# A change to a kernel

A Trainium2 kernel in raw Bass. Each change is traced through the code before it is run; then its result is given, and at the end why.

## The inputs

From the reference program:

~~~python
D_MODEL = 1024
BATCH = 1
SEQ = 256
DEPTH = 2
N_A_LAYERS = DEPTH // 2
N_B_LAYERS = DEPTH - N_A_LAYERS
LRU_WIDTH = D_MODEL
LRU_HEADS = 8
LRU_BLOCK = LRU_WIDTH // LRU_HEADS
CONV_WIDTH = 4
LRU_C = 8.0
ATTN_HEADS = 16
ATTN_HEAD_DIM = 64
ATTN_WIDTH = ATTN_HEADS * ATTN_HEAD_DIM
Q_BLOCK = 128
PEER_HEADS = 8
PEER_NKEYS = 128
PEER_EXPERTS = PEER_NKEYS * PEER_NKEYS
PEER_TOPK = 16
PEER_QDIM = 256
PEER_HALF = PEER_QDIM // 2
PEER_CHUNK = 128
PLE_DIM = 256
EPS = 1e-6
DEPTH_2 = 1
D_ATTN = D_MODEL // 2
HEAD_DIM_A = 64
N_HEADS_A = D_ATTN // HEAD_DIM_A
DILATED_PAIRS = ((128, 1), (512, 4), (2048, 16))
D_REC = D_MODEL - D_ATTN
HGRN_EXPAND = 128
N_HEADS_R = D_REC // HGRN_EXPAND
HEAD_DIM_R = D_REC // N_HEADS_R
HGRN_CHUNK = 32
D_FORGET = N_HEADS_R * HGRN_EXPAND
D_IN = 3 * D_ATTN + 2 * D_FORGET + 2 * D_REC
N_EXPERTS = 32
TOP_K = 4
D_FF = D_MODEL
SWIGLU_LIMIT = 7.0
SWIGLU_ALPHA = 1.702
MOE_BLOCK = 128
_drawn_inputs = setup_inputs
def setup_inputs(seed=0):
    out = dict(first_inputs(seed))
    for name, value in second_inputs(seed + 1).items():
        if name != "x":
            out[name + "_2"] = value
    return out
def setup_inputs(seed=0):
    import zlib
    import numpy as np
    out = dict(_drawn_inputs(seed))
    spreads = {}
    factors = {'a_b_r': 5.425,
     'a_b_i': 5.209,
     'norm_ffn': 2.799,
     'norm_ple': 4.641,
     'hgrn_lb_2': 3.028,
     'hgrn_norm_w_2': 2.674,
     'g_post_ffn_2': 3.97,
     'b_router_2': 2.669,
     'b_gu_2': 8.0,
     'b_down_2': 8.0}
    for name, (base, spread) in spreads.items():
        noise = np.random.default_rng([zlib.crc32(name.encode()), seed]).standard_normal(out[name].shape)
        drawn = base * np.exp(spread * noise) if base else spread * noise
        out[name] = __import__('jax').numpy.asarray(drawn.astype(out[name].dtype))
    for name, factor in factors.items():
        out[name] = (out[name] * factor).astype(out[name].dtype)
    return out
~~~

## The kernel

This version passes the check below. Parts that the changes do not touch are left out, as marked.

~~~python
from contextlib import ExitStack
import numpy as np
import concourse.bass as bass
from concourse import mybir
F32 = mybir.dt.float32
F32R = mybir.dt.float32r
U32 = mybir.dt.uint32
I32 = mybir.dt.int32
ALU = mybir.AluOpType
ACT = mybir.ActivationFunctionType
AX = mybir.AxisListType
P = 128
T = 256
TT = T // P
D = 1024
KC = D // P
EPS = 1e-6
HEADS = 16
PH = 8
NK = 128
TOPK = 16
E2 = 32
DIL_HEADS = 8
REC_HEADS = 4
CHUNK = 32
RING = 2
UNIT = 512
UNITS = 8
PARTS = 3
SLOT = 4096
NEG = -3.0e38
SC = 0.125
STREAM = (
# ... lines 34 to 40 left out
    ("moe", 6, ("D", "D", "D", "DAAA", "A", "A")),
)
BLOCK_TILES = 9
def stream_plan():
    first, ends, engine, nth, unit = {}, [], [], [], {}
    count = {"A": 0, "D": 0, "-": 0}
    for stage, slots, who in STREAM:
        first[stage] = len(ends)
        if stage.startswith(("peer_u", "peer_v")):
            unit[stage] = UNITS * 32 * len(unit)
        for s in range(slots):
            for e in (who[s] if isinstance(who, tuple) else who):
                count[e] += 1
                engine.append(e)
                nth.append(count[e])
            ends.append(len(engine))
    return first, ends, engine, nth, unit
VECS = ("norm_mix0", "norm_mix1", "kv_norm", "norm_ffn0", "norm_ffn1", "norm_ple0", "norm_ple1", "final_norm",
# ... lines 59 to 61 left out
V = {n: i for i, n in enumerate(VECS)}
C_MASK, C_TRI, C_ONES, C_NEG, C_CNT, C_REC, C_RESET = 0, 384, 512, 640, 1024, 1408, 1536
C_IOTA32, C_END = 1792, 1824
def constant_tables():
    k = np.arange(P)[:, None]
    q = np.arange(P)[None, :]
    one = np.ones((P, P), np.float32)
    strict = (k < q).astype(np.float32)
    mask = np.concatenate([strict, one, strict], 1)
    tri = (k > q).astype(np.float32)
    def count(q0, k0):
        d = (q0 + k) - (k0 + q)
        n = ((d >= 0) & (d <= 128)).astype(np.float32)
        n += ((d >= 0) & (d % 4 == 0) & (d <= 512))
        n += ((d >= 0) & (d % 16 == 0) & (d <= 2048))
        return n.astype(np.float32)
    cnt = np.concatenate([count(0, 0), count(128, 0), count(128, 128)], 1)
    neg = np.where(cnt > 0, 0.0, -1e30).astype(np.float32)
    rec = ((k // CHUNK == q // CHUNK) & (k <= q)).astype(np.float32)
    reset = np.tile((np.arange(T) % CHUNK != 0).astype(np.float32), (P, 1))
    iota = np.tile(np.arange(32, dtype=np.float32), (P, 1))
    small = np.concatenate([np.eye(P, dtype=np.float32), np.tile(np.arange(P, dtype=np.float32), (P, 1))], 1)
    late = np.concatenate([mask, tri, one, neg, cnt, rec, reset, iota], 1)
    assert late.shape[1] == C_END
    return small, late
def build(nc, d):
    FIRST, ENDS, TILE_ENGINE, TILE_NTH, FIRST_UNIT = stream_plan()
    SPLIT = {FIRST[k] + s: FIRST_UNIT[k] + UNITS * s for k in FIRST_UNIT for s in range(32)}
    def tile0(stage):
        s = FIRST[stage]
        return ENDS[s - 1] if s else 0
    with ExitStack() as ctx:
        def sb(name, shape, dt=F32):
            return ctx.enter_context(nc.sbuf_tensor(name, shape, dt))
        def sem(name):
            return ctx.enter_context(nc.semaphore(name))
        ring = sb("ring", [P, RING, SLOT])
        big = sb("big", [P, 32768])
        def region(at, *shape):
            n = int(np.prod(shape))
            v = big[:, at:at + n]
            if len(shape) == 2:
                return v.rearrange("p (a b) -> p a b", a=shape[0])
            if len(shape) == 3:
                return v.rearrange("p (a b c) -> p a b c", a=shape[0], b=shape[1])
            return v
# ... lines 108 to 115 left out
        ident = small[:, 0:P]
        iota = small[:, P:2 * P]
# ... lines 118 to 137 left out
        psum = ctx.enter_context(nc.psum_tensor("psum", [P, 8, 512], F32))
        def V8(name):
            return vecs[:, V[name], :]
        hs = region(0, TT, D)
# ... lines 142 to 165 left out
        late = region(12288, C_END)
# ... lines 167 to 200 left out
        bgu = region(4096, 2 * E2, 16)
        bdn = region(5120, D)
        wr = region(6144, KC, E2)
        br = region(6400, E2)
        rank = region(6464, TT, 66)
        G2 = region(6600, TT, 66)
        member = region(6740, TT, E2)
        G = region(6820, TT, E2)
        logit = region(6890, TT, E2)
        gT = region(6960, T)
        tk = region(7220, 64)
        tki = region(7290, 16).bitcast(U32)
        most = region(7310, E2)
        blocks = region(7350, 1).bitcast(I32)
        actT = region(8192, KC, P)
        xgT = region(9216, KC, P)
        S = region(10240, TT, P)
        SG = region(10496, TT, P)
        SGT = region(10752, T)
        Y = region(11008, D)
        xg = region(14336, 2, 2, P)
        sgm = region(14848, 2, 2, P)
        lin = region(15360, 2, 2, P)
        row2 = region(16384, D)
        acc = region(18432, TT, D)
        loaded = [sem(f"half_loaded{i}") for i in range(2 * RING)]
        half_done = sem("half_done")
# ... lines 228 to 232 left out
        tile_done = sem("tile_done")
        act_took = sem("act_took")
        dve_took = sem("dve_took")
# ... lines 236 to 260 left out
        moe_loaded, logits_done, gexp2_in, gexp2_out, g_ready, gT_done, gT_ready, bd_done, act_ready, sig_ready = [
            sem(f"moe_{n}") for n in ("loaded", "logits", "exp_in", "exp_out", "gates", "gates_turned", "gatesT",
                                      "bias_out", "act", "sigmoid")]
        blocks_ready, first_S, gather0_done, gather0_taken, S_ready, moe_done = [sem(f"moe_{n}") for n in (
            "blocks", "first_onehot", "gather0_done", "gather0_taken", "onehot", "done")]
        member_ready, ranks_done = sem("moe_member"), sem("moe_ranks")
# ... lines 267 to 269 left out
        def _(sp):
            sp.dma_start(h[:], d["x"][0].rearrange("(a p) d -> p a d", p=P)).then_inc(x_loaded, 16)
            def half(n, f, src, words=SLOT):
                at = f * words // 2
                sp.dma_start(ring[:, n % RING, at:at + words // 2], src[:, at:at + words // 2]).then_inc(
                    loaded[2 * (n % RING) + f], 16)
            def load(n, src, words=SLOT):
                b = n - RING
                for f in range(2):
                    if b in SPLIT:
                        sp.wait_ge(part_room, SPLIT[b] + UNITS // 2 * (f + 1) + PARTS - 1)
                    elif b >= 0 and f == 0:
                        sp.wait_ge(tile_done, ENDS[b])
                    half(n, f, src, words)
            def plain(stage, w):
                for s in range(w.shape[0]):
                    load(FIRST[stage] + s, w[s])
# ... lines 287 to 313 left out
            n0 = FIRST["moe"]
            w = d["moe"]
            for s in range(RING):
                load(n0 + s, w[0, s])
            sp.wait_ge(blocks_ready, 1)
            n = sp.value_load(blocks[0:1, 0:1], min_val=E2, max_val=2 * E2)
            def turn_of(s, i, src):
                sp.wait_ge(half_done, i * 6 + (s + 7))
                half(n0 + s, 0, src)
                sp.wait_ge(tile_done, i * BLOCK_TILES + ENDS[n0 + s])
                half(n0 + s, 1, src)
            with sp.Fori(0, n - 1) as i:
                for s in range(4):
                    turn_of(s, i, w[i % E2, s + 2])
                for s in range(4, 6):
                    turn_of(s, i, w[(i + 1) % E2, s - 4])
            for s in range(4):
                turn_of(s, n - 1, w[E2 - 1, s + 2])
# ... lines 332 to 335 left out
        def _(pe):
            def slot_in(n, extra=0, halves=(0, 1)):
                for f in halves:
                    pe.wait_ge(loaded[2 * (n % RING) + f], extra + 16 * (n // RING + 1))
                return ring[:, n % RING, :]
# ... lines 341 to 365 left out
            def turn(i, src=hs):
                pe.wait_ge(hs_ready, 2 * (i + 1))
                for b in range(4):
                    for k in range(2):
                        for t in range(TT):
                            c = (2 * b + k) * P
                            mm = pe.transpose(psum[:, 4 + b, k * T + t * P:k * T + (t + 1) * P],
                                              src[:, t, c:c + P], ident)
                    mm.then_inc(turned, 1)
# ... lines 375 to 381 left out
            pe.sem_inc(half_done, 6)
# ... lines 383 to 540 left out
            def spread(i):
                pe.wait_ge(diag_ready, i + 1)
                for k in range(KC):
                    mm = pe.matmul(psum[:, 4 + k // 4, (k % 4) * P:(k % 4 + 1) * P], late[:, C_ONES:C_ONES + P],
                                   diag[:, k, :], start=True, stop=True)
                mm.then_inc(row_done, 1)
# ... lines 547 to 643 left out
            pe.wait_ge(moe_loaded, 80)
# ... lines 645 to 656 left out
            pe.matmul(psum[:, 3, 2 * E2:3 * E2], ones, member[:, 0], start=True, stop=False)
            pe.matmul(psum[:, 3, 2 * E2:3 * E2], ones, member[:, 1], start=False, stop=True).then_inc(ranks_done, 1)
# ... lines 659 to 661 left out
            def gather(bank):
                for k in range(KC):
                    for t in range(TT):
                        mm = pe.matmul(psum[:, bank(k // 4), (k % 4) * P:(k % 4 + 1) * P], hs[:, t, k * P:(k + 1) * P],
                                       S[:, t, :], start=(t == 0), stop=(t == TT - 1))
                    if k % 4 == 3:
                        yield mm
            pe.wait_ge(first_S, 1)
            for mm in gather(lambda b: 5 + b):
                mm.then_inc(gather0_done, 1)
            pe.wait_ge(gather0_taken, 2)
# ... lines 673 to 676 left out
            def scatter(stop):
                for t in range(TT):
                    for c in range(2):
                        mm = pe.matmul(psum[:, 4 + 2 * t + c, :], SGT[:, t * P:(t + 1) * P], Y[:, c * 512:(c + 1) * 512],
                                       start=False, stop=stop, skip_group_check=True)
                return mm
            n0, m0 = FIRST["moe"], tile0("moe")
            n = pe.value_load(blocks[0:1, 0:1], min_val=E2, max_val=2 * E2)
            with pe.Fori(0, n) as i:
                def free(m):
                    j = m - m0
                    if j < 3:
                        pe.wait_ge(act_took, i * 5 + (TILE_NTH[m + 6] - 5))
                    elif TILE_ENGINE[m - 3] == "A":
                        pe.wait_ge(act_took, i * 5 + TILE_NTH[m - 3])
                    else:
                        pe.wait_ge(dve_took, i * 4 + TILE_NTH[m - 3])
                for s in range(4):
                    free(m0 + s)
                    for f in range(4):
                        if f % 2 == 0:
                            w = slot_in(n0 + s, i * 48, (f // 2,)).rearrange("p (g k f) -> p g k f", g=4, k=KC)
                        for k in range(KC):
                            mm = pe.matmul(psum[:, (m0 + s) % 3, f * P:(f + 1) * P], w[:, f, k, :],
                                           xgT[:, k, :], start=(k == 0), stop=(k == KC - 1))
                        if f == 1:
                            mm.then_inc(half_done, 1)
                    mm.then_inc(tile_done, 1)
                    if s == 0:
                        pe.wait_ge(act_took, i * 5 + (TILE_NTH[m0 + 8] - 5))
                        scatter(False)
                pe.wait_ge(S_ready, i + 1)
                free(m0 + 4)
                for t in range(TT):
                    mm = pe.transpose(psum[:, (m0 + 4) % 3, t * P:(t + 1) * P], SG[:, t, :], ident)
                mm.then_inc(tile_done, 1)
                free(m0 + 5)
                free(m0 + 6)
                for mm in gather(lambda b: (m0 + 5 + b) % 3):
                    mm.then_inc(tile_done, 1)
                pe.wait_ge(act_ready, i * 4 + 4)
                for s in range(4, 6):
                    m = m0 + 3 + s
                    free(m)
                    for k in range(KC):
                        if k % 4 == 0:
                            w = slot_in(n0 + s, i * 48, (k // 4,)).rearrange("p (k f) -> p k f", k=KC)
                        mm = pe.matmul(psum[:, m % 3, :], actT[:, k, :], w[:, k, :], start=(k == 0), stop=(k == KC - 1))
                        if k == 3:
                            mm.then_inc(half_done, 1)
                    mm.then_inc(tile_done, 1)
            pe.wait_ge(act_took, n * 5 + (TILE_NTH[m0 + 8] - 5))
# ... lines 729 to 731 left out
        def _(act):
            act.dma_start(small[:], d["small"]).then_inc(small_loaded, 16)
            act.dma_start(vecs[:], d["vecs"]).then_inc(small_loaded, 16)
            def tile_in(m, plus=0):
                act.wait_ge(tile_done, plus + (m + 1))
                return psum[:, m % 3, :]
            def root(i):
                act.wait_ge(var_ready, i + 1)
                act.activation(std[:], ms[:], ACT.Sqrt).then_inc(std_ready, 1)
            def two(x):
                return x.rearrange("p (a b) -> p a b", a=2)
# ... lines 743 to 916 left out
            for b in range(2):
                act.wait_ge(gather0_done, b + 1)
                act.activation(xgT[:, 4 * b:4 * b + 4, :], psum[:, 5 + b, :].rearrange("p (a b) -> p a b", a=4),
                               ACT.Copy).then_inc(gather0_taken, 1)
            m = tile0("moe")
            act.wait_ge(blocks_ready, 1)
            n = act.value_load(blocks[0:1, 0:1], min_val=E2, max_val=2 * E2)
            with act.Fori(0, n) as i:
                for s in range(4):
                    act.wait_ge(dve_took, i * 4 + TILE_NTH[m + s])
                    act.activation(sgm[:, s % 2], xg[:, s % 2], ACT.Sigmoid, scale=1.702).then_inc(sig_ready, 1)
                act.activation(SGT, tile_in(m + 4, i * BLOCK_TILES)[:, 0:T], ACT.Copy).then_inc(act_took, 1)
                for b in range(2):
                    act.activation(xgT[:, 4 * b:4 * b + 4, :],
                                   tile_in(m + 5 + b, i * BLOCK_TILES).rearrange("p (a b) -> p a b", a=4),
                                   ACT.Copy).then_inc(act_took, 1)
                for c in range(2):
                    act.activation(Y[:, c * 512:(c + 1) * 512], tile_in(m + 7 + c, i * BLOCK_TILES),
                                   ACT.Copy).then_inc(act_took, 1)
            root(10)
        @block.vector
        def _(dve):
            def tile_in(m, plus=0):
                dve.wait_ge(tile_done, plus + (m + 1))
                return psum[:, m % 3, :]
            def two(x):
                return x.rearrange("p (a b) -> p a b", a=2)
            def wide(v, n):
                return v.unsqueeze(2).to_broadcast([P, v.shape[1], n])
# ... lines 946 to 1248 left out
            def spread(i, vec, row=row):
                for k in range(KC):
                    j = dve.tensor_scalar(diag[:, k, :], ident, vec[:, k:k + 1], None, ALU.mult)
                j.then_inc(diag_ready, 1)
                dve.wait_ge(row_done, i + 1)
                dve.tensor_copy(row.rearrange("p (a b) -> p a b", a=2), psum[:, 4:6, :])
                dve.drain()
# ... lines 1256 to 1389 left out
            m = tile0("mix_out")
# ... lines 1391 to 1441 left out
            dve.drain()
# ... lines 1443 to 1455 left out
            dve.memset(rank[:, :, 2 * E2:66], -1.0)
            dve.memset(G2[:, :, 2 * E2:66], 0.0)
            for t in range(TT):
                dve.scalar_tensor_tensor(rank[:, t, 0:E2], ranks[:, t, :], 1.0, member[:, t, :], ALU.add, ALU.mult)
                dve.tensor_copy(G2[:, t, 0:E2], G[:, t, :])
                dve.tensor_copy(G2[:, t, E2:2 * E2], G[:, t, :])
            dve.tensor_reduce(most[:, 0:1], psum[:, 3, 2 * E2:3 * E2], AX.X, ALU.max)
            dve.drain()
            for t in range(TT):
                dve.tensor_scalar(rank[:, t, 0:E2], rank[:, t, 0:E2], -1.0, None, ALU.add)
            dve.tensor_scalar(most[:, 1:2], most[:, 0:1], P + 0.5, float(E2), ALU.is_gt, ALU.mult)
            dve.drain()
            for t in range(TT):
                dve.tensor_scalar(rank[:, t, E2:2 * E2], rank[:, t, 0:E2], -float(P), None, ALU.add)
            dve.tensor_scalar(most[:, 2:3], most[:, 1:2], float(E2), None, ALU.add)
            dve.drain()
            dve.tensor_copy(blocks, most[:, 2:3])
            for t in range(TT):
                dve.tensor_scalar(S[:, t, :], iota, rank[:, t, 0:1], None, ALU.is_equal)
            dve.wait_ge(gT_done, 1)
            dve.tensor_copy(gT[0:E2, :], psum[0:E2, 4, 0:T])
            dve.drain().then_inc(first_S, 1)
            dve.drain().then_inc(blocks_ready, 1)
            m = tile0("moe")
            rflat, gflat = (v.rearrange("p a b -> p (a b)") for v in (rank, G2))
            bflat = bgu.rearrange("p a b -> p (a b)")
            n = dve.value_load(blocks[0:1, 0:1], min_val=E2, max_val=2 * E2)
            with dve.Fori(0, n) as i:
                for s in range(4):
                    x = tile_in(m + s, i * BLOCK_TILES)
                    for f in range(2):
                        dve.tensor_scalar(xg[:, s % 2, f, :], x[:, f * P:(f + 1) * P],
                                          bflat[:, bass.ds(i * 16 + (2 * s + f), 1)], 7.0, ALU.add, ALU.min)
                    for f in range(2):
                        j = dve.tensor_scalar(lin[:, s % 2, f, :], x[:, (2 + f) * P:(3 + f) * P],
                                              bflat[:, bass.ds(i * 16 + (8 + 2 * s + f), 1)], 7.0, ALU.add, ALU.min)
                    j.then_inc(dve_took, 1)
                    dve.drain()
                    if s == 0:
                        for t in range(TT):
                            dve.tensor_scalar(S[:, t, :], iota, rflat[:, bass.ds(i + (t * 66 + 1), 1)], None, ALU.is_equal)
                            dve.tensor_scalar(SG[:, t, :], iota, rflat[:, bass.ds(i + t * 66, 1)],
                                              gflat[:, bass.ds(i + t * 66, 1)], ALU.is_equal, ALU.mult)
                        dve.drain().then_inc(S_ready, 1)
                    dve.tensor_scalar(lin[:, s % 2], lin[:, s % 2], -7.0, 1.0, ALU.max, ALU.add)
                    dve.drain()
                    dve.tensor_tensor(lin[:, s % 2], lin[:, s % 2], xg[:, s % 2], ALU.mult)
                    dve.drain()
                    dve.wait_ge(sig_ready, i * 4 + (s + 1))
                    dve.tensor_tensor(actT[:, 2 * s:2 * s + 2, :], lin[:, s % 2], sgm[:, s % 2], ALU.mult).then_inc(act_ready, 1)
# ... lines 1506 to 1513 left out
        def _(pool):
# ... lines 1515 to 1520 left out
            def lows(stage, start, end):
                n0, u0 = FIRST[stage], FIRST_UNIT[stage]
                rounds = (end - start) // 48
                with pool.Fori(0, rounds) as it:
                    for j in range(start, start + 48):
                        low(u0 + j, n0 + j // UNITS, j % UNITS, it)
                for j in range(start + 48 * rounds, end):
                    low(u0 + j, n0 + j // UNITS, j % UNITS)
# ... lines 1529 to 1532 left out
                def distances(b, at):
                    pool.tensor_tensor(away[:, b], iota.unsqueeze(1).to_broadcast([P, 4, P]),
                                       scratch[:, bass.ds(at, 4)].unsqueeze(2).to_broadcast([P, 4, P]),
                                       ALU.subtract).then_inc(away_ready, 1)
# ... lines 1537 to 1544 left out
            for i in range(2):
                pool.dma_start(bgu[:, i * E2:(i + 1) * E2], d["bgu"]).then_inc(moe_loaded, 16)
# ... lines 1547 to 1549 left out
def _columns(w, width=512):
    k, n = w.shape
    return np.ascontiguousarray(
        w.reshape(k // P, P, n // width, width).transpose(2, 1, 0, 3)).reshape(n // width, P, k // P * width)
def _vec(v):
    return v.reshape(-1, 8, P).transpose(2, 0, 1)
def kernel(**inputs):
# ... lines 1557 to 1587 left out
    moe = np.empty((E2, 6, P, SLOT), np.float32)
    moe[:, 0:4] = a["w_gu_2"][0].reshape(E2, KC, P, 2, 4, 2, P).transpose(0, 4, 2, 3, 5, 1, 6).reshape(E2, 4, P, SLOT)
    moe[:, 4:6] = a["w_down_2"][0].reshape(E2, KC, P, 2, 512).transpose(0, 3, 2, 1, 4).reshape(E2, 2, P, SLOT)
    out["moe"] = moe
    out["bgu"] = np.ascontiguousarray(a["b_gu_2"][0].reshape(E2, 16, P).transpose(2, 0, 1))
# ... lines 1593 to 1596 left out
    d = {k: nc.dram_tensor(f"in_{k}", v.shape, F32, kind="ExternalInput").ap() for k, v in out.items()}
    d["out"] = nc.dram_tensor("out_0", (1, T, D), F32, kind="ExternalOutput").ap()
# ... lines 1599 to 1602 left out
~~~

## The check

Each version is built for the chip and then run in the instruction-level simulator with its race detector on. The run must end, and the outputs must be finite and agree with the reference within bounds. A version can fail by a data race, a semaphore race, a deadlock, NaN or inf, wrong values, a read of memory that it has not written, or a refusal by the build. The simulator fills memory that was never written with NaN and refuses most reads of bytes that still belong to an earlier tile. The race detector takes semaphore waits and drains, with what follows from them, as order. Queue order serves between TensorE's matmuls and transposes, except in the row-tile case below; on another engine it does not order a compute instruction's write after an earlier compute instruction's read, whatever the distance. It also counts as data races, when nothing orders them, two engines on one PSUM bank and 32-partition quadrant, reads included; two matmuls from different row tiles of one tiling mode into one bank and quadrant; and two Pool instructions in which different Q7 cores both read or both write the same 16 partitions, the cores being counted from each operand's start partition. A wait on an engine's compute instruction covers its earlier compute instructions. Most reads of SBUF or PSUM bytes last written under another tensor's name are refused, padding included.

## Change 1, to the kernel above

~~~diff
--- before.py
+++ after.py
@@ -38,9 +38,10 @@
     ("peer_q1", 4, "AA"), ("peer_keys1", 1, "A" * 8), ("peer_u1", 32, "AA"), ("peer_v1", 32, "--"),
     ("ple_gate1", 2, "AA"), ("ple_proj1", 1, "DDDD"),
     ("ada", 12, "D"), ("mix_in", 7, ("AA", "AA", "AA", "DD", "AA", "AA", "DD")), ("mix_out", 2, "DD"),
-    ("moe", 6, ("D", "D", "D", "DAAA", "A", "A")),
 )
-BLOCK_TILES = 9
+CAP = 64
+BLOCKS = E2 + T * 4 // CAP
+HALVES = 12
 def stream_plan():
     first, ends, engine, nth, unit = {}, [], [], [], {}
     count = {"A": 0, "D": 0, "-": 0}
@@ -61,7 +62,7 @@
         "ada0", "ada1", "ada2", "ada3", "ada4", "ada5")
 V = {n: i for i, n in enumerate(VECS)}
 C_MASK, C_TRI, C_ONES, C_NEG, C_CNT, C_REC, C_RESET = 0, 384, 512, 640, 1024, 1408, 1536
-C_IOTA32, C_END = 1792, 1824
+C_IOTA32, C_ECOL, C_END = 1792, 1824, 1832
 def constant_tables():
     k = np.arange(P)[:, None]
     q = np.arange(P)[None, :]
@@ -81,7 +82,8 @@
     reset = np.tile((np.arange(T) % CHUNK != 0).astype(np.float32), (P, 1))
     iota = np.tile(np.arange(32, dtype=np.float32), (P, 1))
     small = np.concatenate([np.eye(P, dtype=np.float32), np.tile(np.arange(P, dtype=np.float32), (P, 1))], 1)
-    late = np.concatenate([mask, tri, one, neg, cnt, rec, reset, iota], 1)
+    ecol = np.tile(np.arange(P, dtype=np.float32)[:, None], (1, 8))
+    late = np.concatenate([mask, tri, one, neg, cnt, rec, reset, iota, ecol], 1)
     assert late.shape[1] == C_END
     return small, late
 def build(nc, d):
@@ -198,33 +200,43 @@
         blast = region(31744, 4, 8)
         decay = region(31776, 4, 8)
         ysb = region(18432, TT, D)
-        bgu = region(4096, 2 * E2, 16)
-        bdn = region(5120, D)
-        wr = region(6144, KC, E2)
-        br = region(6400, E2)
-        rank = region(6464, TT, 66)
-        G2 = region(6600, TT, 66)
-        member = region(6740, TT, E2)
-        G = region(6820, TT, E2)
-        logit = region(6890, TT, E2)
-        gT = region(6960, T)
-        tk = region(7220, 64)
-        tki = region(7290, 16).bitcast(U32)
-        most = region(7310, E2)
-        blocks = region(7350, 1).bitcast(I32)
-        actT = region(8192, KC, P)
-        xgT = region(9216, KC, P)
-        S = region(10240, TT, P)
-        SG = region(10496, TT, P)
-        SGT = region(10752, T)
-        Y = region(11008, D)
-        xg = region(14336, 2, 2, P)
-        sgm = region(14848, 2, 2, P)
-        lin = region(15360, 2, 2, P)
+        wring = [ring[:, r // 2, (r % 2) * 2048:(r % 2 + 1) * 2048] for r in range(4)] + [
+            region(at, 2048) for at in (22528, 24576, 26624, 28672, 30720, 4096, 6144, 8192)]
+        bdn = region(10240, D)
+        wr = region(11264, KC, E2)
+        br = region(11520, E2)
+        rank = region(11552, TT, E2)
+        member = region(11616, TT, E2)
+        G = region(11680, TT, E2)
+        logit = region(11744, TT, E2)
+        tk = region(11808, 64)
+        tki = region(11872, 16).bitcast(U32)
+        nb = region(11888, BLOCKS)
+        nth = region(11936, BLOCKS)
+        rs = region(11984, BLOCKS)
+        sel = region(12032, BLOCKS)
+        rankB = region(12080, TT, BLOCKS)
+        blocks = region(12176, 1).bitcast(I32)
+        cell = region(12177, 1).bitcast(I32)
+        experts_of = region(12184, 64).bitcast(I32)
+        S = region(14144, TT, CAP)
+        E = region(14272, CAP)
+        bgu = region(14336, 2 * D)
         row2 = region(16384, D)
-        acc = region(18432, TT, D)
+        Y = region(16384, 512)
+        SGT = region(16896, T)
+        SG = region(17152, TT, 2, CAP)
+        xgT = region(17408, KC, CAP)
+        actT = region(17920, 4, P)
+        g1 = region(18432, 512)
+        sig = region(18944, 512)
+        lin = region(19456, 512)
+        act_sb = region(19968, 512)
+        rankT = region(20480, T)
+        gT = region(20736, T)
+        GB = region(20992, TT, BLOCKS)
+        acc = region(22528, TT, D)
         loaded = [sem(f"half_loaded{i}") for i in range(2 * RING)]
-        half_done = sem("half_done")
         hi_ready = sem("hi_ready")
         lo_ready, pool_lo_ready = sem("lo_ready"), sem("pool_lo_ready")
         part_room = sem("part_room")
@@ -261,8 +273,15 @@
         moe_loaded, logits_done, gexp2_in, gexp2_out, g_ready, gT_done, gT_ready, bd_done, act_ready, sig_ready = [
             sem(f"moe_{n}") for n in ("loaded", "logits", "exp_in", "exp_out", "gates", "gates_turned", "gatesT",
                                       "bias_out", "act", "sigmoid")]
-        blocks_ready, first_S, gather0_done, gather0_taken, S_ready, moe_done = [sem(f"moe_{n}") for n in (
-            "blocks", "first_onehot", "gather0_done", "gather0_taken", "onehot", "done")]
+        w_loaded = [sem(f"moe_w{i}") for i in range(HALVES)]
+        w_free, cell_ready, cell_taken, first_ready = [sem(f"moe_{n}") for n in (
+            "w_free", "expert_ready", "expert_taken", "first_onehot")]
+        nb_ready, start_done, sel_ready, table_done, bgu_zero = [sem(f"moe_{n}") for n in (
+            "nblocks", "starts", "selection", "table", "bias_zero")]
+        gate_up_done, gate_taken, gather_done, x_taken, S_ready, SG_ready, E_ready = [sem(f"moe_{n}") for n in (
+            "gate_up", "gate_taken", "gather_done", "x_taken", "onehot", "gates_onehot", "bias_onehot")]
+        turn_done, actT_taken, actT_taken2, sgt_done, sgt_taken, out_taken, moe_done = [sem(f"moe_{n}") for n in (
+            "act_turned", "act_taken", "act_taken2", "sg_turned", "sg_taken", "out_taken", "done")]
         member_ready, ranks_done = sem("moe_member"), sem("moe_ranks")
         y_ready, out_stored = sem("y_ready"), sem("out_stored")
         block = ctx.enter_context(nc.Block())
@@ -311,24 +330,23 @@
             plain("ada", d["ada"])
             plain("mix_in", d["mix_in"])
             plain("mix_out", d["mix_out"])
-            n0 = FIRST["moe"]
             w = d["moe"]
-            for s in range(RING):
-                load(n0 + s, w[0, s])
-            sp.wait_ge(blocks_ready, 1)
-            n = sp.value_load(blocks[0:1, 0:1], min_val=E2, max_val=2 * E2)
-            def turn_of(s, i, src):
-                sp.wait_ge(half_done, i * 6 + (s + 7))
-                half(n0 + s, 0, src)
-                sp.wait_ge(tile_done, i * BLOCK_TILES + ENDS[n0 + s])
-                half(n0 + s, 1, src)
+            sp.wait_ge(tile_done, ENDS[FIRST["mix_out"]])
+            for r in range(2):
+                sp.dma_start(wring[r], w[0, r]).then_inc(w_loaded[r], 16)
+            sp.wait_ge(tile_done, ENDS[FIRST["mix_out"] + 1])
+            for r in range(2, HALVES):
+                sp.dma_start(wring[r], w[0, r]).then_inc(w_loaded[r], 16)
+            sp.wait_ge(cell_ready, 1)
+            n = sp.value_load(blocks[0:1, 0:1], min_val=E2, max_val=BLOCKS - 1)
             with sp.Fori(0, n - 1) as i:
-                for s in range(4):
-                    turn_of(s, i, w[i % E2, s + 2])
-                for s in range(4, 6):
-                    turn_of(s, i, w[(i + 1) % E2, s - 4])
-            for s in range(4):
-                turn_of(s, n - 1, w[E2 - 1, s + 2])
+                sp.wait_ge(cell_ready, i + 1)
+                e = sp.value_load(cell[0:1, 0:1], min_val=0, max_val=E2 - 1)
+                sp.drain().then_inc(cell_taken, 1)
+                for r in range(HALVES):
+                    sp.wait_ge(w_free, i * HALVES + (r + 1))
+                    sp.dma_start(wring[r], w[e, r]).then_inc(w_loaded[r], 16)
+            sp.sem_inc(cell_taken, 2)
             sp.wait_ge(y_ready, TT)
             sp.dma_start(d["out"][0].rearrange("(a p) d -> p a d", p=P), hs).then_inc(out_stored, 16)
             sp.wait_ge(out_stored, 16)
@@ -379,7 +397,6 @@
                     pe.wait_ge(lo_ready, (0 if it is None else it * 32) + (j + 1 - (j + 1) // 3))
                 return whi[:, j % PARTS, :], wlo[:, j % PARTS, :]
             pe.sem_inc(part_room, 2)
-            pe.sem_inc(half_done, 6)
             pe.wait_ge(small_loaded, 32)
             turn(0)
             pe.wait_ge(xT_ready, 4)
@@ -641,7 +658,7 @@
             spread(2)
             spread(3)
             pe.wait_ge(xT_ready, 40)
-            pe.wait_ge(moe_loaded, 80)
+            pe.wait_ge(moe_loaded, 64)
             for t in range(TT):
                 for k in range(KC):
                     pe.matmul(psum[:, 3, t * E2:(t + 1) * E2], xT[:, k, t * P:(t + 1) * P], wr[:, k, :],
@@ -654,78 +671,89 @@
             pe.matmul(psum[:, 3, 0:E2], strict, member[:, 0], start=True, stop=True)
             pe.matmul(psum[:, 3, E2:2 * E2], ones, member[:, 0], start=True, stop=False)
             pe.matmul(psum[:, 3, E2:2 * E2], strict, member[:, 1], start=False, stop=True)
-            pe.matmul(psum[:, 3, 2 * E2:3 * E2], ones, member[:, 0], start=True, stop=False)
-            pe.matmul(psum[:, 3, 2 * E2:3 * E2], ones, member[:, 1], start=False, stop=True).then_inc(ranks_done, 1)
+            for t in range(TT):
+                mm = pe.matmul(psum[0:E2, 5, 0:BLOCKS], member[:, t], ones[:, 0:BLOCKS], start=(t == 0), stop=(t == 1))
+            mm.then_inc(ranks_done, 1)
             for t in range(TT):
                 mm = pe.transpose(psum[0:E2, 4, t * P:(t + 1) * P], G[:, t, :], ident)
             mm.then_inc(gT_done, 1)
-            def gather(bank):
+            pe.wait_ge(nb_ready, 1)
+            for t in range(TT):
+                pe.transpose(psum[0:E2, 6, t * P:(t + 1) * P], rank[:, t, :], ident)
+            pe.matmul(psum[0:E2, 5, 64:64 + BLOCKS], strict[0:E2, 0:E2], nb[0:E2, :], start=True, stop=True)
+            pe.matmul(psum[0:1, 5, 128:129], ones[0:E2, 0:1], nb[0:E2, 0:1], start=True, stop=True).then_inc(start_done, 1)
+            pe.wait_ge(sel_ready, 1)
+            for t in range(TT):
+                o = psum[:, 7, t * BLOCKS:(t + 1) * BLOCKS]
+                pe.matmul(o, rankT[0:E2, t * P:(t + 1) * P], sel[0:E2, :], start=True, stop=False)
+                pe.matmul(o, ones[0:E2, :], rs[0:E2, :], start=False, stop=True)
+                pe.matmul(psum[:, 7, (2 + t) * BLOCKS:(3 + t) * BLOCKS], gT[0:E2, t * P:(t + 1) * P], sel[0:E2, :],
+                          start=True, stop=True)
+            pe.matmul(psum[0:1, 7, 4 * BLOCKS:5 * BLOCKS], late[0:E2, C_ECOL:C_ECOL + 1], sel[0:E2, :],
+                      start=True, stop=True).then_inc(table_done, 1)
+            def gather():
                 for k in range(KC):
                     for t in range(TT):
-                        mm = pe.matmul(psum[:, bank(k // 4), (k % 4) * P:(k % 4 + 1) * P], hs[:, t, k * P:(k + 1) * P],
+                        mm = pe.matmul(psum[:, 2, k * CAP:(k + 1) * CAP], hs[:, t, k * P:(k + 1) * P],
                                        S[:, t, :], start=(t == 0), stop=(t == TT - 1))
-                    if k % 4 == 3:
-                        yield mm
-            pe.wait_ge(first_S, 1)
-            for mm in gather(lambda b: 5 + b):
-                mm.then_inc(gather0_done, 1)
-            pe.wait_ge(gather0_taken, 2)
+                mm.then_inc(gather_done, 1)
+            def scatter(stop):
+                for t in range(TT):
+                    for c in range(2):
+                        r = slice(CAP * c, CAP * (c + 1))
+                        mm = pe.matmul(psum[:, 4 + 2 * t + c, :], SGT[r, t * P:(t + 1) * P], Y[r, :],
+                                       start=False, stop=stop, skip_group_check=True)
+                return mm
+            pe.wait_ge(first_ready, 1)
+            gather()
             for t in range(TT):
                 for c in range(2):
                     pe.matmul(psum[:, 4 + 2 * t + c, :], gT[0:E2, t * P:(t + 1) * P],
                               bdn[0:E2, c * 512:(c + 1) * 512], start=True, stop=False, skip_group_check=True)
-            def scatter(stop):
+            n = pe.value_load(blocks[0:1, 0:1], min_val=E2, max_val=BLOCKS - 1)
+            with pe.Fori(0, n) as i:
+                pe.wait_ge(E_ready, i + 1)
+                pe.wait_ge(x_taken, i + 1)
+                pe.wait_ge(sgt_taken, i + 1)
+                for b in range(2):
+                    for c in range(2):
+                        pe.matmul(psum[CAP * c:CAP * (c + 1), b, :], E, bgu[:, (2 * b + c) * 512:(2 * b + c + 1) * 512],
+                                  start=True, stop=False, skip_group_check=True)
+                for k in range(KC):
+                    pe.wait_ge(w_loaded[k], i * 16 + 16)
+                    for b in range(2):
+                        for c in range(2):
+                            mm = pe.matmul(psum[CAP * c:CAP * (c + 1), b, :], xgT[:, k, :],
+                                           wring[k][:, (2 * b + c) * 512:(2 * b + c + 1) * 512],
+                                           start=False, stop=(k == KC - 1), skip_group_check=True)
+                        if b == 0 and k == KC - 1:
+                            mm.then_inc(gate_up_done, 1)
+                    mm.then_inc(w_free, 1)
+                pe.wait_ge(out_taken, i + 1)
+                scatter(False)
+                pe.wait_ge(S_ready, i + 1)
+                gather()
+                pe.wait_ge(act_ready, i + 1)
+                for c in range(4):
+                    mm = pe.transpose(psum[:, 3, c * P:(c + 1) * P], act_sb[:, c * P:(c + 1) * P], ident)
+                    if c % 2:
+                        mm.then_inc(turn_done, 1)
+                pe.wait_ge(SG_ready, i + 1)
                 for t in range(TT):
-                    for c in range(2):
-                        mm = pe.matmul(psum[:, 4 + 2 * t + c, :], SGT[:, t * P:(t + 1) * P], Y[:, c * 512:(c + 1) * 512],
-                                       start=False, stop=stop, skip_group_check=True)
-                return mm
-            n0, m0 = FIRST["moe"], tile0("moe")
-            n = pe.value_load(blocks[0:1, 0:1], min_val=E2, max_val=2 * E2)
-            with pe.Fori(0, n) as i:
-                def free(m):
-                    j = m - m0
-                    if j < 3:
-                        pe.wait_ge(act_took, i * 5 + (TILE_NTH[m + 6] - 5))
-                    elif TILE_ENGINE[m - 3] == "A":
-                        pe.wait_ge(act_took, i * 5 + TILE_NTH[m - 3])
-                    else:
-                        pe.wait_ge(dve_took, i * 4 + TILE_NTH[m - 3])
-                for s in range(4):
-                    free(m0 + s)
-                    for f in range(4):
-                        if f % 2 == 0:
-                            w = slot_in(n0 + s, i * 48, (f // 2,)).rearrange("p (g k f) -> p g k f", g=4, k=KC)
-                        for k in range(KC):
-                            mm = pe.matmul(psum[:, (m0 + s) % 3, f * P:(f + 1) * P], w[:, f, k, :],
-                                           xgT[:, k, :], start=(k == 0), stop=(k == KC - 1))
-                        if f == 1:
-                            mm.then_inc(half_done, 1)
-                    mm.then_inc(tile_done, 1)
-                    if s == 0:
-                        pe.wait_ge(act_took, i * 5 + (TILE_NTH[m0 + 8] - 5))
-                        scatter(False)
-                pe.wait_ge(S_ready, i + 1)
-                free(m0 + 4)
-                for t in range(TT):
-                    mm = pe.transpose(psum[:, (m0 + 4) % 3, t * P:(t + 1) * P], SG[:, t, :], ident)
-                mm.then_inc(tile_done, 1)
-                free(m0 + 5)
-                free(m0 + 6)
-                for mm in gather(lambda b: (m0 + 5 + b) % 3):
-                    mm.then_inc(tile_done, 1)
-                pe.wait_ge(act_ready, i * 4 + 4)
-                for s in range(4, 6):
-                    m = m0 + 3 + s
-                    free(m)
-                    for k in range(KC):
-                        if k % 4 == 0:
-                            w = slot_in(n0 + s, i * 48, (k // 4,)).rearrange("p (k f) -> p k f", k=KC)
-                        mm = pe.matmul(psum[:, m % 3, :], actT[:, k, :], w[:, k, :], start=(k == 0), stop=(k == KC - 1))
-                        if k == 3:
-                            mm.then_inc(half_done, 1)
-                    mm.then_inc(tile_done, 1)
-            pe.wait_ge(act_took, n * 5 + (TILE_NTH[m0 + 8] - 5))
+                    mm = pe.transpose(psum[:, 1, t * P:(t + 1) * P], SG[:, t].rearrange("p a b -> p (a b)"), ident)
+                mm.then_inc(sgt_done, 1)
+                pe.wait_ge(x_taken, i + 2)
+                for j in range(4):
+                    pe.wait_ge(w_loaded[8 + j], i * 16 + 16)
+                    if j % 2 == 0:
+                        pe.wait_ge(actT_taken2 if j else actT_taken, i + 1)
+                    for f in range(2):
+                        for c in range(2):
+                            mm = pe.matmul(psum[CAP * c:CAP * (c + 1), 2, :], actT[:, j, f * CAP:(f + 1) * CAP],
+                                           wring[8 + j][:, (2 * f + c) * 512:(2 * f + c + 1) * 512],
+                                           start=(j + f == 0), stop=(j + f == 4), skip_group_check=True)
+                    mm.then_inc(w_free, 1)
+            pe.wait_ge(out_taken, n + 1)
             scatter(True).then_inc(moe_done, 1)
             spread(4)
         @block.scalar
@@ -914,25 +942,24 @@
             root(9)
             act.wait_ge(gexp2_in, 1)
             act.activation(tk[:, 16:32], tk[:, 16:32], ACT.Exp).then_inc(gexp2_out, 1)
-            for b in range(2):
-                act.wait_ge(gather0_done, b + 1)
-                act.activation(xgT[:, 4 * b:4 * b + 4, :], psum[:, 5 + b, :].rearrange("p (a b) -> p a b", a=4),
-                               ACT.Copy).then_inc(gather0_taken, 1)
-            m = tile0("moe")
-            act.wait_ge(blocks_ready, 1)
-            n = act.value_load(blocks[0:1, 0:1], min_val=E2, max_val=2 * E2)
+            act.sem_inc(out_taken, 1)
+            act.sem_inc(sgt_taken, 1)
+            act.wait_ge(gather_done, 1)
+            act.activation(xgT, psum[:, 2, :].rearrange("p (a b) -> p a b", a=KC), ACT.Copy).then_inc(x_taken, 1)
+            act.wait_ge(cell_ready, 1)
+            n = act.value_load(blocks[0:1, 0:1], min_val=E2, max_val=BLOCKS - 1)
             with act.Fori(0, n) as i:
-                for s in range(4):
-                    act.wait_ge(dve_took, i * 4 + TILE_NTH[m + s])
-                    act.activation(sgm[:, s % 2], xg[:, s % 2], ACT.Sigmoid, scale=1.702).then_inc(sig_ready, 1)
-                act.activation(SGT, tile_in(m + 4, i * BLOCK_TILES)[:, 0:T], ACT.Copy).then_inc(act_took, 1)
-                for b in range(2):
-                    act.activation(xgT[:, 4 * b:4 * b + 4, :],
-                                   tile_in(m + 5 + b, i * BLOCK_TILES).rearrange("p (a b) -> p a b", a=4),
-                                   ACT.Copy).then_inc(act_took, 1)
-                for c in range(2):
-                    act.activation(Y[:, c * 512:(c + 1) * 512], tile_in(m + 7 + c, i * BLOCK_TILES),
-                                   ACT.Copy).then_inc(act_took, 1)
+                act.wait_ge(gate_taken, i + 1)
+                act.activation(sig, g1, ACT.Sigmoid, scale=1.702).then_inc(sig_ready, 1)
+                act.wait_ge(gather_done, i + 2)
+                act.activation(xgT, psum[:, 2, :].rearrange("p (a b) -> p a b", a=KC), ACT.Copy).then_inc(x_taken, 1)
+                act.wait_ge(turn_done, i * 2 + 1)
+                act.activation(actT[:, 0:2, :], psum[:, 3, 0:256].rearrange("p (a b) -> p a b", a=2),
+                               ACT.Copy).then_inc(actT_taken, 1)
+                act.wait_ge(sgt_done, i + 1)
+                act.activation(SGT, psum[:, 1, 0:T], ACT.Copy).then_inc(sgt_taken, 1)
+                act.wait_ge(w_free, i * HALVES + HALVES)
+                act.activation(Y, psum[:, 2, :], ACT.Copy).then_inc(out_taken, 1)
             root(10)
         @block.vector
         def _(dve):
@@ -1439,6 +1466,8 @@
             dve.memset(member, 0.0)
             dve.memset(Y, 0.0)
             dve.memset(SGT, 0.0)
+            dve.memset(sel, 0.0)
+            dve.memset(region(12184, 64), 0.0)
             dve.drain()
             i32 = late[:, C_IOTA32:C_IOTA32 + E2]
             for k in range(4):
@@ -1453,56 +1482,68 @@
             dve.drain().then_inc(member_ready, 1)
             dve.wait_ge(ranks_done, 1)
             ranks = psum[:, 3, 0:2 * E2].rearrange("p (a b) -> p a b", a=2)
-            dve.memset(rank[:, :, 2 * E2:66], -1.0)
-            dve.memset(G2[:, :, 2 * E2:66], 0.0)
-            for t in range(TT):
-                dve.scalar_tensor_tensor(rank[:, t, 0:E2], ranks[:, t, :], 1.0, member[:, t, :], ALU.add, ALU.mult)
-                dve.tensor_copy(G2[:, t, 0:E2], G[:, t, :])
-                dve.tensor_copy(G2[:, t, E2:2 * E2], G[:, t, :])
-            dve.tensor_reduce(most[:, 0:1], psum[:, 3, 2 * E2:3 * E2], AX.X, ALU.max)
-            dve.drain()
-            for t in range(TT):
-                dve.tensor_scalar(rank[:, t, 0:E2], rank[:, t, 0:E2], -1.0, None, ALU.add)
-            dve.tensor_scalar(most[:, 1:2], most[:, 0:1], P + 0.5, float(E2), ALU.is_gt, ALU.mult)
-            dve.drain()
-            for t in range(TT):
-                dve.tensor_scalar(rank[:, t, E2:2 * E2], rank[:, t, 0:E2], -float(P), None, ALU.add)
-            dve.tensor_scalar(most[:, 2:3], most[:, 1:2], float(E2), None, ALU.add)
-            dve.drain()
-            dve.tensor_copy(blocks, most[:, 2:3])
-            for t in range(TT):
-                dve.tensor_scalar(S[:, t, :], iota, rank[:, t, 0:1], None, ALU.is_equal)
+            counts = psum[0:E2, 5, 0:BLOCKS]
+            for t in range(TT):
+                dve.scalar_tensor_tensor(rank[:, t, :], ranks[:, t, :], 1000.0, member[:, t, :], ALU.add, ALU.mult)
+            dve.tensor_scalar(nb[0:E2, :], counts, CAP + 0.5, 1.0, ALU.is_gt, ALU.add)
+            dve.drain()
+            for t in range(TT):
+                dve.tensor_scalar(rank[:, t, :], rank[:, t, :], -1000.0, None, ALU.add)
+            for k in range(2, T // CAP):
+                dve.scalar_tensor_tensor(nb[0:E2, :], counts, CAP * k + 0.5, nb[0:E2, :], ALU.is_gt, ALU.add)
+                dve.drain()
+            dve.drain().then_inc(nb_ready, 1)
             dve.wait_ge(gT_done, 1)
             dve.tensor_copy(gT[0:E2, :], psum[0:E2, 4, 0:T])
-            dve.drain().then_inc(first_S, 1)
-            dve.drain().then_inc(blocks_ready, 1)
-            m = tile0("moe")
-            rflat, gflat = (v.rearrange("p a b -> p (a b)") for v in (rank, G2))
-            bflat = bgu.rearrange("p a b -> p (a b)")
-            n = dve.value_load(blocks[0:1, 0:1], min_val=E2, max_val=2 * E2)
+            dve.wait_ge(start_done, 1)
+            dve.tensor_tensor(nth[0:E2, :], iota[0:E2, 0:BLOCKS], psum[0:E2, 5, 64:64 + BLOCKS], ALU.subtract)
+            dve.tensor_copy(rankT[0:E2, :], psum[0:E2, 6, 0:T])
+            dve.tensor_copy(blocks[0:1, :], psum[0:1, 5, 128:129])
+            dve.drain()
+            dve.tensor_tensor(rs[0:E2, :], nth[0:E2, :], nb[0:E2, :], ALU.is_lt)
+            dve.drain()
+            dve.scalar_tensor_tensor(sel[0:E2, :], nth[0:E2, :], -0.5, rs[0:E2, :], ALU.is_gt, ALU.mult)
+            dve.drain()
+            dve.scalar_tensor_tensor(rs[0:E2, :], sel[0:E2, :], -float(CAP), nth[0:E2, :], ALU.mult, ALU.mult)
+            dve.drain().then_inc(sel_ready, 1)
+            dve.tensor_copy(E, sel[:, 0:1].to_broadcast([P, CAP])).then_inc(E_ready, 1)
+            dve.wait_ge(table_done, 1)
+            dve.tensor_copy(rankB, psum[:, 7, 0:2 * BLOCKS].rearrange("p (a b) -> p a b", a=2))
+            dve.tensor_copy(GB, psum[:, 7, 2 * BLOCKS:4 * BLOCKS].rearrange("p (a b) -> p a b", a=2))
+            dve.tensor_copy(experts_of[0:1, 0:BLOCKS], psum[0:1, 7, 4 * BLOCKS:5 * BLOCKS])
+            dve.drain()
+            dve.tensor_copy(cell[0:1, :], experts_of[0:1, 1:2])
+            for t in range(TT):
+                dve.tensor_scalar(S[:, t, :], iota[:, 0:CAP], rankB[:, t, 0:1], None, ALU.is_equal)
+            dve.drain().then_inc(first_ready, 1)
+            dve.drain().then_inc(cell_ready, 1)
+            rflat, gflat = (v.rearrange("p a b -> p (a b)") for v in (rankB, GB))
+            n = dve.value_load(blocks[0:1, 0:1], min_val=E2, max_val=BLOCKS - 1)
             with dve.Fori(0, n) as i:
-                for s in range(4):
-                    x = tile_in(m + s, i * BLOCK_TILES)
-                    for f in range(2):
-                        dve.tensor_scalar(xg[:, s % 2, f, :], x[:, f * P:(f + 1) * P],
-                                          bflat[:, bass.ds(i * 16 + (2 * s + f), 1)], 7.0, ALU.add, ALU.min)
-                    for f in range(2):
-                        j = dve.tensor_scalar(lin[:, s % 2, f, :], x[:, (2 + f) * P:(3 + f) * P],
-                                              bflat[:, bass.ds(i * 16 + (8 + 2 * s + f), 1)], 7.0, ALU.add, ALU.min)
-                    j.then_inc(dve_took, 1)
-                    dve.drain()
-                    if s == 0:
-                        for t in range(TT):
-                            dve.tensor_scalar(S[:, t, :], iota, rflat[:, bass.ds(i + (t * 66 + 1), 1)], None, ALU.is_equal)
-                            dve.tensor_scalar(SG[:, t, :], iota, rflat[:, bass.ds(i + t * 66, 1)],
-                                              gflat[:, bass.ds(i + t * 66, 1)], ALU.is_equal, ALU.mult)
-                        dve.drain().then_inc(S_ready, 1)
-                    dve.tensor_scalar(lin[:, s % 2], lin[:, s % 2], -7.0, 1.0, ALU.max, ALU.add)
-                    dve.drain()
-                    dve.tensor_tensor(lin[:, s % 2], lin[:, s % 2], xg[:, s % 2], ALU.mult)
-                    dve.drain()
-                    dve.wait_ge(sig_ready, i * 4 + (s + 1))
-                    dve.tensor_tensor(actT[:, 2 * s:2 * s + 2, :], lin[:, s % 2], sgm[:, s % 2], ALU.mult).then_inc(act_ready, 1)
+                dve.wait_ge(gather_done, i + 1)
+                for t in range(TT):
+                    j = dve.tensor_scalar(S[:, t, :], iota[:, 0:CAP], rflat[:, bass.ds(i + (t * BLOCKS + 1), 1)], None,
+                                          ALU.is_equal)
+                j.then_inc(S_ready, 1)
+                for t in range(TT):
+                    j = dve.tensor_scalar(SG[:, t], iota[:, 0:CAP].unsqueeze(1).to_broadcast([P, 2, CAP]),
+                                          rflat[:, bass.ds(i + t * BLOCKS, 1)], gflat[:, bass.ds(i + t * BLOCKS, 1)],
+                                          ALU.is_equal, ALU.mult)
+                j.then_inc(SG_ready, 1)
+                dve.wait_ge(gate_up_done, i + 1)
+                dve.tensor_scalar(g1, psum[:, 0, :], 7.0, None, ALU.min).then_inc(gate_taken, 1)
+                dve.wait_ge(w_free, i * HALVES + KC)
+                dve.tensor_scalar(lin, psum[:, 1, :], 7.0, -7.0, ALU.min, ALU.max)
+                dve.drain()
+                dve.scalar_tensor_tensor(lin, lin, 1.0, g1, ALU.add, ALU.mult)
+                dve.drain()
+                dve.wait_ge(sig_ready, i + 1)
+                dve.tensor_tensor(act_sb, lin, sig, ALU.mult).then_inc(act_ready, 1)
+                dve.tensor_copy(E, sel[:, bass.ds(i + 1, 1)].to_broadcast([P, CAP])).then_inc(E_ready, 1)
+                dve.wait_ge(turn_done, i * 2 + 2)
+                dve.tensor_copy(actT[:, 2:4, :], psum[:, 3, 256:512].rearrange("p (a b) -> p a b", a=2)).then_inc(actT_taken2, 1)
+                dve.wait_ge(cell_taken, i + 1)
+                dve.tensor_copy(cell[0:1, :], experts_of[0:1, bass.ds(i + 2, 1)]).then_inc(cell_ready, 1)
             dve.wait_ge(moe_done, 1)
             for t in range(TT):
                 dve.tensor_copy(acc[:, t, :].rearrange("p (a b) -> p a b", a=2), psum[:, 4 + 2 * t:6 + 2 * t, :])
@@ -1542,8 +1583,9 @@
                         distances(b, it * 8 + (4 * b + 8))
                 lows(f"peer_v{l}", PARTS - 1, 256)
             pool.wait_ge(hs_ready, 18)
-            for i in range(2):
-                pool.dma_start(bgu[:, i * E2:(i + 1) * E2], d["bgu"]).then_inc(moe_loaded, 16)
+            pool.memset(bgu, 0.0).then_inc(bgu_zero, 1)
+            pool.wait_ge(bgu_zero, 1)
+            pool.dma_start(bgu[0:E2, :], d["bgu"]).then_inc(moe_loaded, 16)
             pool.dma_start(bdn[0:E2, :], d["bdn"]).then_inc(moe_loaded, 16)
             pool.dma_start(wr, d["wr"]).then_inc(moe_loaded, 16)
             pool.dma_start(br[0:1, :], d["br"]).then_inc(moe_loaded, 16)
@@ -1585,11 +1627,11 @@
     out["ada"] = _columns(a["w_ada_2"][0])
     out["mix_in"] = _columns(a["w_in_2"][0])
     out["mix_out"] = _columns(a["w_out_2"][0])
-    moe = np.empty((E2, 6, P, SLOT), np.float32)
-    moe[:, 0:4] = a["w_gu_2"][0].reshape(E2, KC, P, 2, 4, 2, P).transpose(0, 4, 2, 3, 5, 1, 6).reshape(E2, 4, P, SLOT)
-    moe[:, 4:6] = a["w_down_2"][0].reshape(E2, KC, P, 2, 512).transpose(0, 3, 2, 1, 4).reshape(E2, 2, P, SLOT)
+    moe = np.empty((E2, HALVES, P, 2048), np.float32)
+    moe[:, 0:8] = a["w_gu_2"][0].reshape(E2, KC, P, 2048)
+    moe[:, 8:12] = a["w_down_2"][0].reshape(E2, 2, 4, P, D).transpose(0, 2, 3, 1, 4).reshape(E2, 4, P, 2048)
     out["moe"] = moe
-    out["bgu"] = np.ascontiguousarray(a["b_gu_2"][0].reshape(E2, 16, P).transpose(2, 0, 1))
+    out["bgu"] = a["b_gu_2"][0]
     out["bdn"] = a["b_down_2"][0]
     out["wr"] = np.ascontiguousarray(a["w_router_2"][0].reshape(KC, P, E2).transpose(1, 0, 2))
     out["br"] = a["b_router_2"]
~~~

### Trace

**1. The diff, hunk by hunk.**
- STREAM loses its "moe" row. CAP=64, BLOCKS=32+1024/64=48 and HALVES=12 appear.
- `late` gains 8 columns, `C_ECOL`.
- Regions move: `wring` of 12 half slots, `bdn`, `rank`, `nb`, `nth`, `rs`, `sel`, `rankB`, `cell`, `experts_of`, `S`, `SG`, `E`, `bgu`, `Y`, `SGT`, `xgT`, `actT`, `g1`, `sig`, `lin`, `act_sb` and others.
- Semaphores: `w_loaded[12]`, `w_free`, `cell_ready`, `cell_taken`, `turn_done`, `sgt_done` and others replace the old ones.
- SP loads the weights of an expert read at run time.
- PE: block counts, starts, selection table, then a loop over banks 0 to 7 with 64-partition outputs.
- ACT: sigmoid and copies out of banks 1, 2 and 3.
- DVE: table, one-hots, gate arithmetic, copy of half of bank 3, next expert.
- Pool: zeroes `bgu` and loads 32 rows. Host: new layouts of `moe` and `bgu`.

**2. Regions.** `nb` 11888-11936, `nth` to 11984, `rs` to 12032, `sel` to 12080, `rankB` to 12176, `blocks` 12176, `cell` 12177, `experts_of` 12184-12248. `late` spans 12288-14120, `S` 14144-14272, `E` to 14336, `bgu` to 16384. `Y`, `SGT` and `SG` fill 16384-17408, over `row2`; then `xgT` to 17920, `actT` to 18432, the four work tiles to 20480, `rankT`, `gT`, and `GB` to 21088. The wring pieces are 22528-32768 and 4096-10240. No two overlap while live, apart from `row2` under `Y`, whose last use is left out. Whether slot 0 of the ring is the first slot of `mix_out` depends on left-out STREAM rows.

**3. Block count.** Can n exceed 47? `nb` is 1 plus one for each of 64.5, 128.5 and 192.5 passed. With 1024 assignments the sum is at most floor(16 + 32·63/64) = 47. `rflat` at t=1, i=46 reads 48+47=95, inside 96. `experts_of` at i+2=48 lies inside 64 zeroed words. Both indices are in range.

**4. Table mathematics.** `rank` is the rank for members and -1000 otherwise. `sel[e,b]` is 1 for 0 <= b-start < nb, and `rs` ends as -64·nth on selected cells, so `rankB` = rank - 64·nth. `E` takes a column of `sel`, zeroed on all 128 partitions beforehand; `bgu` is zeroed and then filled, with `bgu_zero` between. `moe_loaded` gets four 16s = 64, matching PE's wait.

**5. Weight layout.** `wring[k]` columns (2b+c)·512 give gate for b=0 and up for b=1, half c on partitions 64c. The transposed chunk j, half f, is feature 512f+128j+p. `moe[8+j]` holds (p, f, D), so columns (2f+c)·512 match. The values agree with the old formula.

**6. SP handshake.** Trip 0 waits `cell_ready` 1, increments `cell_taken` to 1 and waits `w_free` 1 to 12. DVE trip 0 waits `cell_taken` 1. The last DVE trip, i=n-1, waits n; SP gives n-1 in its loop plus 2. No wait is starved. Each `w_loaded[r]` has only one DMA in flight, because its refill follows `w_free`.

**7. Banks 0, 1 and 2.** DVE reads bank 0 after `gate_up_done` while PE is in bank 1. It reads bank 1 after `w_free` i·12+8. Next trip, PE waits `E_ready`, which follows both reads, and `sgt_taken` for ACT's read of bank 1. In bank 2, gather follows `out_taken` and the down product follows `x_taken` i+2. All three banks hold.

**8. Scatter row tiles.** `SGT[r]`, `Y[r]` use rows 0-63 for c=0 and rows 64-127 for c=1, into banks 4/6 and 5/7 respectively. No bank receives both 64-row tiles. The bias matmuls use K=32, which is another mode.

**9. Bank 3, trip 0.** Can ACT read bank 3 while PE still writes it? PE:
`mm = pe.transpose(psum[:, 3, c * P:(c + 1) * P], ...)`, with `if c % 2: mm.then_inc(turn_done, 1)`.
After c=1 `turn_done` is 1, and PE goes on at once to c=2 and c=3, writing bank 3 columns 256-511 on all partitions. ACT does `act.wait_ge(turn_done, i * 2 + 1)`, which is 1 in trip 0, then reads `psum[:, 3, 0:256]`, all four quadrants of bank 3. PE has no wait between c=1 and c=2. ACT's read and PE's writes at c=2,3 are therefore unordered in one bank and quadrant. The columns are disjoint, but the Trainium skill's PSUM page says collisions go by bank and quadrant and that disjoint columns still collide. This is a PSUM bank conflict.

**10. The two readers of bank 3.** DVE does `dve.wait_ge(turn_done, i * 2 + 2)` and reads `psum[:, 3, 256:512]`. ACT's read of 0:256 needs only count 1. Nothing in DVE's chain waits for `actT_taken`; only PE does. ACT read and DVE read of the same bank are unordered too, and the check counts reads. Second conflict, same trip.

**11. `SG` across trips.** DVE trip 1 waits `gather_done` 2, posted by PE's trip-0 gather, and writes `SG`. PE's trip-0 transposes of `SG` come after that gather and after the activation transposes; their signal is `sgt_done`, on which only ACT waits. DVE's trip-0 waits end at `turn_done` 2 and `cell_taken` 1. The former is posted before the `SG` transposes, and SP posts the latter before any `w_free` wait. So the write of `SG` in trip 1 is not ordered after PE's read in trip 0. This is an SBUF race.

**12. Remaining tiles.** `S` is rewritten after `gather_done`. `E` is rewritten after `w_free` +8. `act_sb`, `g1` and `lin` are rewritten after `turn_done` of the trip before, which itself follows `act_ready`. `sig` is rewritten after `gate_taken`, which covers DVE's earlier read. `actT[:, 0:2]` follows ACT's own wait for `w_free`. These close.

**13. Weighing.** Arithmetic, counts and handshakes appear sound, so neither a hang nor wrong values comes first. The bank 3 conflict of step 9 is present in the first trip whatever the timing, because no wait lies between the accesses. Steps 10 and 11 add two more races. The residual doubt is left-out aliasing or a builder refusal. The forecast is a data race, met first on PSUM bank 3.

Verdict before the run: it fails with a data race (chance of passing: 4 in 100).

### Result

The version failed with a data race.

~~~text
PsumBankConflict: PSUM bank conflict (core 0): Activation READ(psum) and the earlier PE WRITE(psum) both use PSUM bank 3, partitions 0-31, and nothing orders them: the earlier instruction is PE instruction #11400 and engine Activation is only synchronized with PE instructions through #11398.
Prior Instruction I-6175 :  PE Matmult out=[dt.float32@psum_set+1920:[[4096, 128], [1, 128]]] in=[dt.float32@small_set:[[256, 128], [1, 128]], dt.float32@big_set+20352:[[32768, 128], [1, 128]]] start_tensor_calc=True stop_tensor_calc=True is_transpose=True tile_size=(128, 128) tile_position=(0, 0)  update:S[moe_act_turned]++1
Current Instruction I-8419 : ACT Activation wait:S[moe_act_turned]>=R[Activation_tmp_8416] out=[dt.float32@big_set+17920:[[32768, 128], [1, 256]]] in=[dt.float32@psum_set+1536:[[4096, 128], [1, 256]], 0, 1, 0] func=ActivationFunctionType.Copy  update:S[moe_act_taken]++1
~~~

## Trying a fix

Step 9 found it. PE instruction #11400, I-6175, writes `psum_set+1920`, bank 3 column 384, so c=3. ACT's I-8419 reads `psum_set+1536`, ordered only through #11398, the c=1 transpose. Steps 10 and 11 also hold and are mended here.

~~~diff
--- before.py
+++ after.py
@@ -954,5 +954,5 @@
                 act.wait_ge(gather_done, i + 2)
                 act.activation(xgT, psum[:, 2, :].rearrange("p (a b) -> p a b", a=KC), ACT.Copy).then_inc(x_taken, 1)
-                act.wait_ge(turn_done, i * 2 + 1)
+                act.wait_ge(turn_done, i * 2 + 2)
                 act.activation(actT[:, 0:2, :], psum[:, 3, 0:256].rearrange("p (a b) -> p a b", a=2),
                                ACT.Copy).then_inc(actT_taken, 1)
@@ -1541,6 +1541,7 @@
                 dve.tensor_tensor(act_sb, lin, sig, ALU.mult).then_inc(act_ready, 1)
                 dve.tensor_copy(E, sel[:, bass.ds(i + 1, 1)].to_broadcast([P, CAP])).then_inc(E_ready, 1)
-                dve.wait_ge(turn_done, i * 2 + 2)
+                dve.wait_ge(actT_taken, i + 1)
                 dve.tensor_copy(actT[:, 2:4, :], psum[:, 3, 256:512].rearrange("p (a b) -> p a b", a=2)).then_inc(actT_taken2, 1)
+                dve.wait_ge(sgt_done, i + 1)
                 dve.wait_ge(cell_taken, i + 1)
                 dve.tensor_copy(cell[0:1, :], experts_of[0:1, bass.ds(i + 2, 1)]).then_inc(cell_ready, 1)
~~~

ACT now reads bank 3 after all four transposes, and DVE reads it after ACT, so PE, ACT and DVE take turns. The `sgt_done` wait orders the next write of `SG` after its transposes. PE reaches both signals without waiting for DVE's copy, so no cycle forms, and all counts stay the same. The remaining risk is a later fault in the loop or its tail, where left-out regions such as `diag` might alias something. Chance of passing: 82 in 100.

The patched version passed the check.

The run confirms that the three edited waits together satisfy the check; none was tested alone, and the patched version was not run on a chip. The patch cures the fault: one wait covers every write to bank 3, one separates its two readers, and one protects `SG`. It gives up ACT's copy beside the c=2 and c=3 transposes, and the overlap of the two copies. The `sgt_done` wait could stand later, before the next write of `SG`.

## Why change 1 failed

The check counts a bank and 32-partition quadrant as shared even where the columns are disjoint, and the Trainium skill's PSUM page measured the same on trn2. Before the change, in the `moe` loop, `tile_done` rose only once a tile was complete, and each tile had one reading engine. `SG` was rewritten only after a `tile_done` count that lay past its transposes.

A run on a chip can be harmed: that page measured TensorE writes against ScalarE reads as error 1004, with mostly wrong data for colliding readers. How often these two accesses would overlap was not run.

The trace in hindsight. The forecast was right, and step 9 decided it, with the engines, bank and semaphore that the message gives; the message does not print the count. Steps 10 and 11 also hold by the code, though the message reports neither and neither was run alone. The patched version orders DVE's read of bank 3 by `dve.wait_ge(actT_taken, i + 1)`, and the rewrite of `SG` by `dve.wait_ge(sgt_done, i + 1)` at the end of the trip before. Step 2 left the `row2` and ring slot questions to left-out lines.

To carry over. When a semaphore signals part of a PSUM bank as ready, check whether the producer keeps writing that same bank and 32-partition quadrant after the signal, and whether a second reader on another engine uses them with no wait between the two readers. Disjoint columns do not keep the accesses apart.
